# A change to a kernel

A Trainium2 kernel in Tile. Each change is traced through the code before it is run; then its result is given, and at the end why.

## The inputs

From the reference program:

~~~python
D_MODEL = 1024
BATCH = 1
SEQ = 1024
DEPTH = 1
N_META = 16
GRID_W = 64
EXPAND = 2
D_MIX = EXPAND * D_MODEL
GLA_WIDTH = D_MIX // 2
GLA_HEADS = 4
GLA_DV = GLA_WIDTH // GLA_HEADS
GLA_DK = GLA_DV // 2
GLA_KEY_WIDTH = GLA_HEADS * GLA_DK
GLA_GATE_RANK = 16
GLA_TAU = 16.0
GLA_CHUNK = 64
NA_WIDTH = D_MIX - GLA_WIDTH
NA_HEAD_DIM = 64
NA_HEADS = NA_WIDTH // NA_HEAD_DIM
NA_WIN_H_MAX = 8
NA_WIN_W = 16
RMS_EPS = 1e-6
IN_SPLIT_WIDTHS = (GLA_KEY_WIDTH, GLA_KEY_WIDTH, GLA_WIDTH, GLA_GATE_RANK, GLA_GATE_RANK, GLA_WIDTH,
                   NA_WIDTH, NA_WIDTH, NA_WIDTH, NA_WIDTH)
D_IN_PROJ = sum(IN_SPLIT_WIDTHS)
kernel_name = "hybrid_gla_natten_meta_encoder"
_drawn_inputs = setup_inputs
def setup_inputs(seed: int = 0) -> dict:
    key = jax.random.key(seed)
    ks = jax.random.split(key, 16)
    f32 = jnp.float32
    nrm = lambda k, s, sc: jax.random.normal(k, s, f32) * sc
    return {
        "x": nrm(ks[0], (BATCH, SEQ, D_MODEL), 1.0),
        "meta_tokens": nrm(ks[1], (N_META, D_MODEL), 1.0),
        "norm_g": 1.0 + nrm(ks[2], (DEPTH, D_MODEL), 0.02),
        "w_in": nrm(ks[3], (DEPTH, D_MODEL, D_IN_PROJ), D_MODEL ** -0.5),
        "w_decay_fwd": nrm(ks[4], (DEPTH, GLA_GATE_RANK, GLA_KEY_WIDTH), GLA_GATE_RANK ** -0.5),
        "b_decay_fwd": nrm(ks[5], (DEPTH, GLA_KEY_WIDTH), 0.1),
        "w_decay_bwd": nrm(ks[6], (DEPTH, GLA_GATE_RANK, GLA_KEY_WIDTH), GLA_GATE_RANK ** -0.5),
        "b_decay_bwd": nrm(ks[7], (DEPTH, GLA_KEY_WIDTH), 0.1),
        "gla_out_norm_g": 1.0 + nrm(ks[8], (DEPTH, GLA_DV), 0.02),
        "q_norm_g": 1.0 + nrm(ks[9], (DEPTH, NA_HEAD_DIM), 0.02),
        "k_norm_g": 1.0 + nrm(ks[10], (DEPTH, NA_HEAD_DIM), 0.02),
        "rpb": nrm(ks[11], (DEPTH, NA_HEADS, 2 * NA_WIN_H_MAX - 1, 2 * NA_WIN_W - 1), 0.02),
        "meta_bias": nrm(ks[12], (DEPTH, NA_HEADS, N_META), 0.02),
        "w_out": nrm(ks[13], (DEPTH, D_MIX, D_MODEL), D_MIX ** -0.5),
    }
def setup_inputs(seed=0):
    import zlib
    import numpy as np
    out = dict(_drawn_inputs(seed))
    spreads = {}
    factors = {'norm_g': 3.417,
     'b_decay_fwd': 4.758,
     'b_decay_bwd': 4.898,
     'gla_out_norm_g': 7.612,
     'q_norm_g': 8.0,
     'k_norm_g': 8.0,
     'rpb': 8.0,
     'meta_bias': 8.0}
    for name, (base, spread) in spreads.items():
        noise = np.random.default_rng([zlib.crc32(name.encode()), seed]).standard_normal(out[name].shape)
        drawn = base * np.exp(spread * noise) if base else spread * noise
        out[name] = __import__('jax').numpy.asarray(drawn.astype(out[name].dtype))
    for name, factor in factors.items():
        out[name] = (out[name] * factor).astype(out[name].dtype)
    return out
~~~

## The kernel

This version passes the check below. Parts that the changes do not touch are left out, as marked.

~~~python
import heapq
from contextlib import ExitStack
import concourse.bass as bass
import concourse.tile as tile
from concourse import mybir
from concourse._compat import with_exitstack
F32 = mybir.dt.float32
F32R = mybir.dt.float32r
U32 = mybir.dt.uint32
AF = mybir.ActivationFunctionType
OP = mybir.AluOpType
AX = mybir.AxisListType
# ... lines 13 to 16 left out
NKB = 8
# ... lines 18 to 22 left out
class Sched:
    def __init__(self):
        self.pe = 0.0
        self.heap = []
# ... lines 27 to 33 stand in the diff
            if not state:
                state.append(1)
                fn()
        self.n += 1
        heapq.heappush(self.heap, (self.pe + ns, self.n, once))
        return once
    def adv(self, ns):
        self.pe += ns
        while self.heap and self.heap[0][0] <= self.pe:
            heapq.heappop(self.heap)[2]()
    def flush(self):
        while self.heap:
            heapq.heappop(self.heap)[2]()
    def step_filler(self):
        if self.filler is None:
            return False
        try:
            c = next(self.filler)
        except StopIteration:
# ... lines 53 to 83 stand in the diff
    tc: tile.TileContext,
    x: bass.AP,
    xp: bass.AP,
    meta: bass.AP,
# ... lines 88 to 105 left out
):
    nc = tc.nc
    pe, dve, act, pool, sp = nc.tensor, nc.vector, nc.scalar, nc.gpsimd, nc.sync
    S = Sched()
    ctx.enter_context(tc.manual_schedule())
    def f32(ap):
        return ap.bitcast(F32)
    psum = ctx.enter_context(tc.tile_pool(name="psum", bufs=2, space=PSUM))
    dram = ctx.enter_context(tc.tile_pool(name="dram", bufs=1, space=DRAM))
    con = ctx.enter_context(tc.tile_pool(name="con", bufs=1))
    wp = ctx.enter_context(tc.tile_pool(name="wp", bufs=NW))
    shr = ctx.enter_context(tc.tile_pool(name="shr", bufs=4))
    upool_cm = tc.tile_pool(name="upool", bufs=1, side="right")
# ... lines 119 to 121 left out
    def ps_tile(tag, name, bufs):
        return psum.tile([128, 512], F32, tag=tag, name=name, bufs=bufs)
    ident = con.tile([128, 128], F32, name="ident")
# ... lines 125 to 133 left out
        pieces.extend((key, i, a) for i, a in enumerate(aps))
# ... lines 135 to 143 left out
    split = {}
# ... lines 145 to 151 left out
    def piece_split(j):
        if j < len(pieces):
            n = pieces[j][2].shape[1]
            wh = wp.tile([128, 512], F32R, tag="wh", name=f"wh{j}")
            wl = wp.tile([128, 512], F32R, tag="wl", name=f"wl{j}")
            r = raw.pop(j)
            if j % 2 == 0:
                act.activation(wh[:, :n], r[:, :n], AF.Copy)
                pool.tensor_tensor(wl[:, :n], r[:, :n], f32(wh[:, :n]), OP.subtract)
            else:
                dve.tensor_copy(wh[:, :n], r[:, :n])
                dve.tensor_tensor(wl[:, :n], r[:, :n], f32(wh[:, :n]), OP.subtract)
            split[(pieces[j][0], pieces[j][1])] = (wh, wl)
            piece_dma(j + NRAW)
    nsplit = [0]
    def pump():
        piece_split(nsplit[0])
        nsplit[0] += 1
    uh = upool.tile([128, NKB, 1024], F32R, name="uh")
    ul = upool.tile([128, NKB, 1024], F32R, name="ul")
    um = upool.tile([128, NKB, 48], F32R, name="um")
# ... lines 173 to 177 left out
    xt = {}
    def x_load(b, q):
        t = zt_tile(f"x{b}")
        if b == 8:
            q.dma_start(t[:16], meta)
        else:
            q.dma_start(t, xp[b])
        xt[b] = t
    sp.dma_start(gbc, normg)
    x_load(8, act)
    x_load(0, sp)
    for j in range(NRAW):
        piece_dma(j)
    act.dma_start(ident, c_ident)
    act.dma_start(qkg_t, qkg)
# ... lines 193 to 201 stand in the diff
        act.activation(j0[:n], t[:n, :512], AF.Square, accum_out=st[:n, 0:1])
        act.activation(j1[:n], t[:n, 512:], AF.Square, accum_out=st[:n, 1:2])
# ... lines 204 to 209 stand in the diff
                k = 4 * half + kk
                pe.transpose(pt[:, kk * n : kk * n + n], t[:n, k * 128 : k * 128 + 128], ident[:n, :n])
            src = pt[:, : 4 * n].rearrange("p (k n) -> p k n", k=4)
            ks = slice(4 * half, 4 * half + 4)
            if b == 8:
                act.activation(um[:, ks, 0:16], src, AF.Copy)
                dve.tensor_tensor(um[:, ks, 32:48], src, f32(um[:, ks, 0:16]), OP.subtract)
            else:
                cs = slice(b * 128, b * 128 + 128)
                act.activation(uh[:, ks, cs], src, AF.Copy)
                dve.tensor_tensor(ul[:, ks, cs], src, f32(uh[:, ks, cs]), OP.subtract)
        S.adv(900)
    def mm3(ps, ah, al, bh, bl, start, stop):
        pe.matmul(ps, ah, bh, start=start, stop=False)
        pe.matmul(ps, ah, bl, start=False, stop=False)
        pe.matmul(ps, al, bh, start=False, stop=stop)
    def natural(key, b, c0, c1, pump_last=False):
        ps = ps_tile("pd", f"pn_{key[0]}{key[1]}_{b}", 2)
        cs = slice(b * 128, b * 128 + 128)
        for k in range(NKB):
            while (key, k) not in split:
                pump()
            wh, wl = split[(key, k)]
            mm3(ps[:, : c1 - c0], uh[:, k, cs], ul[:, k, cs], wh[:, c0:c1], wl[:, c0:c1], k == 0, k == NKB - 1)
            if pump_last:
                pump()
            yield 3 * (c1 - c0) / 2.4
        return ps
    def transposed(key, half, c0, pump_last=False):
        ps = ps_tile("pd", f"pz_{key[0]}{key[1]}_{c0}_{half}", 2)
        ts = slice(half * 512, half * 512 + 512)
        for k in range(NKB):
            while (key, k) not in split:
                pump()
            wh, wl = split[(key, k)]
# ... lines 245 to 250 left out
    def meta_natural(key, c0, c1):
        ps = ps_tile("pd", f"pm_{key[0]}{key[1]}", 2)
        for k in range(NKB):
            while (key, k) not in split:
                pump()
            wh, wl = split[(key, k)]
# ... lines 257 to 270 left out
    nap = na_stack.enter_context(tc.tile_pool(name="nap", bufs=1))
# ... lines 272 to 278 left out
    def na_static():
        for a in range(2):
            pool.memset(f32(K1[a][:, 8, :]), 0.0)
            pool.memset(f32(K2[a][64 * a : 64 * a + 64, 8, :]), 0.0)
        pool.memset(V0, 0.0)
        pool.memset(f32(MB), 0.0)
        for b0, b1 in ((0, 5), (5, 9)):
            st = zt_tile(f"mask{b0}")
            n = (b1 - b0) * BLK
            for a in range(2):
                act.dma_start(st[64 * a : 64 * a + 64, :n], c_mask[:, b0 * BLK : b1 * BLK])
            sv = st[:, :n].rearrange("p (b t) -> p b t", t=BLK)
            dve.tensor_copy(K2[0][64:128, b0:b1], sv[64:128])
            dve.tensor_copy(K2[1][0:64, b0:b1], sv[0:64])
        ho = zt_tile("hot")
        for a in range(2):
            act.dma_start(ho[64 * a : 64 * a + 64, 0:512], c_hot)
        for e in range(2):
            es = slice(256 * e, 256 * e + 256)
            dve.tensor_copy(Q2[0][e][64:128], ho[64:128, es])
            dve.tensor_copy(Q2[1][e][0:64], ho[0:64, es])
        mb = zt_tile("mb")
        act.dma_start(mb[:, 0:576], mbias)
        mbv = mb[:, 0:576].rearrange("p (h m) -> p h m", h=16)
        for lo in (0, 64):
            dve.tensor_copy(MB[lo : lo + 16], mbv[lo : lo + 16])
        mh = shr.tile([128, 1024], F32R, tag="zt", name="mh", bufs=3)
        mhv = mh[:, 0:576].rearrange("p (h m) -> p h m", h=16)
        for lo in (32, 96):
            dve.tensor_copy(mhv[lo : lo + 32], mbv[lo : lo + 32])
            dve.tensor_tensor(MB[lo : lo + 32], mbv[lo : lo + 32], f32(mhv[lo : lo + 32]), OP.subtract)
    nat, vnat, kvm = {}, {}, {}
    def dense_na(p):
        key = ("na", p)
        vn = nap.tile([128, 8, 128], F32, tag="vnat", name=f"vnat{p}")
        vnat[p] = vn
        nat[p] = []
        def tile_evac(ps, b):
            sq = nap.tile([128, 256], F32, tag="sq", name=f"sq{p}_{b}", bufs=2)
            ss = nap.tile([128, 4], F32, tag="ss", name=f"ss{p}_{b}", bufs=2)
            act.activation(sq, ps[:, 0:256], AF.Square)
            act.activation(vn[:, b, :], ps[:, 256:384], AF.Copy)
            dve.tensor_reduce(ss, sq.rearrange("p (a d) -> p a d", a=4), AX.X, OP.add)
            rstd(ss, ss, 1.0 / 64, 4)
            def fin():
                qk = nap.tile([128, 256], F32, tag="nat", name=f"nat{p}_{b}", bufs=12)
                dve.tensor_tensor(
                    qk.rearrange("p (a d) -> p a d", a=4),
                    ps[:, 0:256].rearrange("p (a d) -> p a d", a=4),
                    ss[:, :, None].to_broadcast([128, 4, 64]),
                    OP.mult,
# ... lines 330 to 346 stand in the diff
        sm = nap.tile([16, 2], F32, tag="kvs", name=f"kvs{p}", bufs=1)
        act.activation(tmp, ps[32:48, 0:256], AF.Copy)
        dve.tensor_tensor(kv, ps[0:16, 0:256], tmp, OP.add)
        act.activation(tmp[:, 0:128], kv[:, 0:128], AF.Square)
        dve.tensor_reduce(sm, tmp[:, 0:128].rearrange("p (a d) -> p a d", a=2), AX.X, OP.add)
        rstd(sm, sm, 1.0 / 64, 2)
        def fin_m():
            dve.tensor_tensor(
                kv[:, 0:128].rearrange("p (a d) -> p a d", a=2),
                kv[:, 0:128].rearrange("p (a d) -> p a d", a=2),
                sm[:, :, None].to_broadcast([16, 2, 64]),
                OP.mult,
# ... lines 359 to 371 stand in the diff
        sp.dma_start(V0[0:32], vn[0:32])
        sp.dma_start(V0[36:92], vn[32:88])
        sp.dma_start(V1[4:100], vn[32:128])
        for g in range(4):
            for b in (g, g + 4):
                sp.dma_start(V0[32:36, b], kv[4 * g : 4 * g + 4, 128:256])
                sp.dma_start(V1[0:4, b], kv[4 * g : 4 * g + 4, 128:256])
        for b, g in ((2, 3), (7, 0)):
            sp.dma_start(V0[124:128, b], kv[4 * g : 4 * g + 4, 128:256])
            sp.dma_start(V1[100:104, b], kv[4 * g : 4 * g + 4, 128:256])
        pm = ps_tile("pt", f"kmt{p}", 1)
        pe.transpose(pm[:, 0:16], kv[:, 0:128], ident[:16, :16])
        dve.tensor_scalar(
            kmr[:, 0:32].rearrange("p (a m) -> p a m", a=2),
            pm[:, None, 0:16].to_broadcast([128, 2, 16]),
            gk_t, None, OP.mult,
        )
        dve.tensor_scalar(kmr[:, 32:36], pm[:, 0:4], gk_t, None, OP.mult)
        km = kmr.rearrange("p (b m) -> p b m", b=9)
        for a in range(2):
            r = slice(64 * a, 64 * a + 64)
            o = slice(64 - 64 * a, 128 - 64 * a)
            ms = slice(MSLOT, MSLOT + 4)
            dve.tensor_copy(K1[a][r, :, ms], km[r])
            dve.tensor_tensor(K2[a][r, :, ms], km[r], f32(K1[a][r, :, ms]), OP.subtract)
# ... lines 397 to 403 stand in the diff
            bs = slice(4 * hb, 4 * hb + 4)
            for a in range(2):
                r = slice(64 * a, 64 * a + 64)
                for d0, s0, n in ((0, 0, 32), (36, 32, 96)):
                    act.activation(K1[a][r, bs, d0 : d0 + n], src[r, :, s0 : s0 + n], AF.Copy, scale=gk_t[r])
                    dve.scalar_tensor_tensor(
                        K2[a][r, bs, d0 : d0 + n], src[r, :, s0 : s0 + n], gk_t[r],
                        f32(K1[a][r, bs, d0 : d0 + n]), OP.mult, OP.subtract,
                    )
                o = slice(64 - 64 * a, 128 - 64 * a)
# ... lines 414 to 421 stand in the diff
        for bb in range(2):
            pe.transpose(pt[:, bb * 128 : bb * 128 + 128], nat[p][2 * i + bb][:, 0:128], ident)
        src = pt[:, 0:256].rearrange("p (b r c) -> p b r c", b=2, r=16, c=8)
        def v(ap):
            return ap.rearrange("p (r b c) -> p b r c", r=16, b=2, c=8)
        for a in range(2):
# ... lines 428 to 430 left out
            q1 = nap.tile([128, 256], F32R, tag=f"Q1_{a}", name=f"Q1_{p}{a}{i}", bufs=2)
            act.activation(v(q2[r]), src[r], AF.Copy)
            dve.tensor_tensor(v(q1[o]), src[r], v(f32(q2[r])), OP.subtract)
            pool.tensor_scalar(q1[r], f32(q2[r]), 1.0, 0.0, OP.mult, OP.add)
            Q1[a] = (q1, q2)
    wt = {}
    def wt_load(head):
        if head < 16:
            t = nap.tile([128, 808], F32, tag="wt", name=f"wt{head}", bufs=3)
            sp.dma_start(t, wtab[head])
            wt[head] = t
    def chunks(i, R):
        w = 92 if R == 0 else 100
        if i in (0, 3):
            tail = 128 if R == 0 else 104
            return [(0, w), (w, w), (2 * w, tail)]
        return [(c * w, w) for c in range(4)]
    def qk(p, i, R, a):
        sb = START_BLOCK[i]
        w, k0 = (92, 0) if R == 0 else (100, 32)
        ps = ps_tile("ps", f"s{p}{i}{R}{a}", 2)
        q1, q2 = Q1[a]
        qs = slice(R * 128, R * 128 + 128)
        dst = ps[:, 0 : 4 * w].rearrange("p (b t) -> p b t", b=4)
# ... lines 455 to 475 stand in the diff
                off = (92 if i == 0 else 0) if R == 0 else 404 + (100 if i == 0 else 0)
                dve.tensor_tensor_reduce(
# ... lines 478 to 499 stand in the diff
                t = nap.tile([128, 512], F32, tag="PT", name=f"PT{p}{i}{R}{a}", bufs=3)
                w = ch[0][1]
                act.activation(t[:w, 0:256], pp[:w, 0:256], AF.Copy)
                w = ch[2][1]
                e = 128 * len(ch)
                dve.tensor_copy(t[:w, 256:e], pp[:w, 256:e])
                PT.append(t)
            return PT
        def pv(u, PT):
            i, R = u
            ch = chunks(i, R)
            if i % 2 == 0 and R == 0:
                po[0] = ps_tile("po", f"po{p}{i}", 1)
            u4 = (i % 2) * 2 + R
            V = V0 if R == 0 else V1
            for c, (c0, w) in enumerate(ch):
# ... lines 516 to 522 left out
            if u4 == 3:
# ... lines 524 to 526 left out
                dve.tensor_tensor(gv, po[0].rearrange("p (i r c) -> p i r c", i=2, r=16, c=16), gv, OP.mult)
                if i == 3:
                    sp.dma_start(o_scr[8 + p], g)
        for s in range(len(units) + 1):
            PT = None
            if prev is not None:
                PT = transposes(*prev)
                pu = prev[0]
                yield ("w", 107 * 2 * len(chunks(*pu)))
            if s < len(units):
                prev = (units[s], *softmax(units[s]))
                yield ("w", 620)
                i, R = units[s]
                if R == 1 and i < 3:
                    q_prep(p, i + 1)
# ... lines 542 to 554 stand in the diff
    G = {}
    def dense_gz(h):
        key = ("gz", h)
        q = zt_tile(f"gq{h}", gpool[0] if h % 2 else None)
        k = zt_tile(f"gk{h}", gpool[0] if h % 2 else None)
        for half in range(2):
            ps = yield from transposed(key, half, 0)
            act.activation(
                seq_view(q)[:, 4 * half : 4 * half + 4],
                ps.rearrange("p (b r c) -> p b r c", b=4, r=16, c=8), AF.Copy, scale=128.0 ** -0.5,
            )
        ps = ps_tile("pd", f"pkm{h}", 2)
        for kk in range(NKB):
            wh, wl = split[(key, kk)]
            pe.matmul(ps[:, 0:48], wh[:, 128:256], um[:, kk, :], start=kk == 0, stop=False)
            pe.matmul(ps[:, 0:16], wl[:, 128:256], um[:, kk, 0:16], start=False, stop=kk == NKB - 1)
            yield 214
        km = shr.tile([128, 32], F32, tag="gkm", name=f"gkm{h}", bufs=2)
        act.activation(km[:, 16:32], ps[:, 32:48], AF.Copy)
        dve.tensor_tensor(km[:, 0:16], ps[:, 0:16], km[:, 16:32], OP.add)
        kmT_g[h] = km
        for half in range(2):
            ps = yield from transposed(key, half, 128, pump_last=half == 1)
            gate_evac(ps, k, half)
        gz[h] = (q, k)
        S.done.add(("gz", h))
        yield 0
    rst = shr.tile([128, 9, 32], F32, tag="rst", name="rst", bufs=1)
    def r_prep():
        RS = G["RS"]
        pool.memset(f32(RS[96:128]), 0.0)
        for b in range(9):
            n = 16 if b == 8 else 128
            pt = ps_tile("pt", f"rt{b}", 1)
            pe.transpose(pt[:32, :n], rst[:n, b], ident[:n, :n])
            if b == 8:
                d = [RS[32 * j : 32 * j + 32, 1024:1040] for j in range(3)]
                s = pt[:32, :16]
            else:
                d = [seq_view(RS[32 * j : 32 * j + 32, 0:1024])[:, b] for j in range(3)]
                s = pt[:32, :128].rearrange("p (r c) -> p r c", r=16)
            act.activation(d[0], s, AF.Copy)
            dve.tensor_tensor(d[1], s, f32(d[0]), OP.subtract)
            act.activation(d[2], s, AF.Copy)
            yield ("w", 107)
            yield ("gap", 800)
    def gv_tile(h, name):
        if h == 0:
            return nap.tile([128, 256], F32, tag="nat", name=name, bufs=12)
        return gpool[0].tile([128, 256], F32, tag="gvst", name=name, bufs=2)
    def dense_gv(h):
        key = ("gv", h)
        n = 288 if h == 0 else 256
        ps = yield from meta_natural(key, 0, n)
        vm = shr.tile([16, 256], F32, tag="gvm", name=f"gvm{h}", bufs=2)
# ... lines 610 to 623 left out
        S.defer(1600, lambda: S.done.add(("gv", h)))
        yield 0
    def dense_gg(h):
        key = ("gg", h)
        g = gpool[0].tile([128, 2, 1024], F32, tag="gt", name=f"gt{h}")
        for f in range(2):
            for half in range(2):
                ps = yield from transposed(key, half, 128 * f, pump_last=f == 1 and half == 1)
# ... lines 632 to 634 left out
        S.done.add(("gg", h))
        yield 0
    def gla_static():
        gp = gpool[0]
        G["wd"] = [gp.tile([128, 512], F32R, name=f"wd{d}") for d in range(2)]
        G["RS"] = gp.tile([128, 1040], F32R, name="RS")
        G["bd"] = gp.tile([128, 2, 4], F32, name="bd")
        G["gn"] = gp.tile([128, 256], F32, name="gn")
        G["tri"] = gp.tile([128, 2, 128], F32, name="tri")
        G["ones"] = gp.tile([128, 128], F32, name="ones")
        sp.dma_start(G["bd"], bdec)
        sp.dma_start(G["gn"], gng)
        sp.dma_start(G["tri"], c_tri)
        pool.memset(G["ones"], 1.0)
        for d in range(2):
            st = gp.tile([128, 1024], F32, tag="ga", name=f"wdst{d}", bufs=2)
            for j in range(3):
                sp.dma_start(st[32 * j : 32 * j + 32, 0:512], wdec[d])
            w = G["wd"][d]
            pool.memset(f32(w[96:128]), 0.0)
            dve.tensor_copy(w[0:96], st[0:96, 0:512])
# ... lines 656 to 661 stand in the diff
        yield ("need", ("gv", h))
        q, k = gz[h]
        km, vm = kmT_g[h], vm_g[h]
        RS, wd, bd, ones = G["RS"], G["wd"], G["bd"], G["ones"]
# ... lines 666 to 688 stand in the diff
                if d == 1:
                    s_in, s_out = s_in[:, ::-1], s_out[:, ::-1]
                dve.tensor_tensor_scan(s_out, ones, s_in, 0.0, OP.mult, OP.add)
# ... lines 692 to 737 stand in the diff
            pt = ps_tile("pt", f"pk{h}{d}{n}", 1)
            pe.transpose(pt[:, 0:128], Ks[d][:, ns], ident)
            kn = gp.tile([128, 128], F32, tag="kn", name=f"kn{h}{d}{n}", bufs=3)
            act.activation(kn, pt[:, 0:128], AF.Copy)
            def u():
                ps = ps_tile("pp", f"pu{h}{d}{n}", 2)
                pe.matmul(ps[:, 0:256], kn, v[:, n], start=True, stop=True)
                return ps
            return u
        nxt = state(1, 7)
# ... lines 748 to 754 stand in the diff
            yield ("w", 540)
            if n < 7:
                T = gp.tile([128, 256], F32, tag="tb", name=f"tb{h}{n}", bufs=2)
                dve.tensor_tensor(T, ps[:, 0:256], SB[:, n], OP.add)
# ... lines 759 to 767 stand in the diff
            act.activation(on, po[:, 0:256], AF.Square, accum_out=st[:, 0:1])
            rstd(st[:, 1:2], st[:, 0:1], 1.0 / 256, 1)
            def p1():
                dve.scalar_tensor_tensor(on, po[:, 0:256], st[:, 1:2], G["gn"], OP.mult, OP.mult)
            def p2():
                f1()
                pt = ps_tile("pt", f"po{h}{n}t", 1)
                for f in range(2):
                    pe.transpose(pt[:, f * 128 : f * 128 + 128], on[:, f * 128 : f * 128 + 128], ident)
                og = gp.tile([128, 2, 128], F32, tag="og", name=f"og{h}{n}", bufs=2)
                dve.tensor_tensor(
                    og, pt[:, 0:256].rearrange("p (f t) -> p f t", f=2), gt[:, :, n * 128 : n * 128 + 128], OP.mult
                )
                sp.dma_start(o_scr[2 * h : 2 * h + 2, :, n * 128 : n * 128 + 128].rearrange("f p t -> p f t"), og)
            f1 = S.defer(1500, p1)
            return f1, S.defer(2500, p2)
        pend = None
        for n in range(8):
            ns = slice(n * 128, n * 128 + 128)
            u = state(0, n) if n < 7 else None
            pa = ps_tile("ps", f"pa{h}{n}", 2)
            for d in range(2):
                pe.matmul(pa[:, d * 128 : d * 128 + 128], Ks[d][:, ns], Qs[d][:, ns], start=True, stop=True)
            at = gp.tile([128, 128], F32, tag="at", name=f"at{h}{n}", bufs=2)
            dve.tensor_tensor(at, pa[:, 128:256], G["tri"][:, 0], OP.mult)
            dve.copy_predicated(at, G["tri"][:, 1].bitcast(U32), pa[:, 0:128])
# ... lines 794 to 796 left out
            po = ps_tile("po", f"po{h}{n}", 1)
            pe.matmul(po[:, 0:256], Qs[0][:, ns], SF, start=True, stop=False)
            if n < 7:
                pe.matmul(po[:, 0:256], Qs[1][:, ns], SB[:, n], start=False, stop=False)
            if u is not None:
                ps = u()
                T = gp.tile([128, 256], F32, tag="tb", name=f"tf{h}{n}", bufs=2)
                dve.tensor_tensor(T, ps[:, 0:256], SF, OP.add)
                SF = gp.tile([128, 256], F32, tag="tf", name=f"sf{h}{n}", bufs=2)
                dve.tensor_scalar(SF, T, cs[0][:, n + 1 : n + 2], None, OP.mult)
            yield ("w", 1290)
            pe.matmul(po[:, 0:256], at, v[:, n], start=False, stop=True)
            if pend is not None:
# ... lines 810 to 859 stand in the diff
        yield from dense_gz(0)
# ... lines 861 to 898 stand in the diff
    "x", "xp", "meta", "normg", "w_na", "w_gz", "w_gv0", "w_gv", "w_gg", "w_o", "wdec", "bdec",
    "gng", "qkg", "wtab", "mbias", "c_mask", "c_hot", "c_ident", "c_tri",
]
def _layout(i):
# ... lines 903 to 912 left out
    gq, gk, gv, rf, rb, gg, nq, nk, nv, ng = np.split(
# ... lines 914 to 923 left out
    L["w_gg"] = np.stack([gg[:, :, 256 * h : 256 * h + 256] for h in range(4)])
    L["w_o"] = a["w_out"][0].reshape(16, 128, 2, 512).transpose(0, 2, 1, 3)
    wd = np.zeros((2, 32, 512), f4)
    wd[0, 0:16] = a["w_decay_fwd"][0]
    wd[1, 16:32] = a["w_decay_bwd"][0]
    L["wdec"] = wd
# ... lines 930 to 1001 left out
~~~

## The check

Each version is built for the chip and then run in the instruction-level simulator with its race detector on. The run must end, and the outputs must be finite and agree with the reference within bounds. A version can fail by a data race, a semaphore race, a deadlock, NaN or inf, wrong values, a read of memory that it has not written, or a refusal by the build. The simulator fills memory that was never written with NaN and refuses most reads of bytes that still belong to an earlier tile. Tile gives a tile its slot at its first write; tiles of one tag take their slots in the order in which the code first writes them, while other ready work may be reordered; a deadlock over slots is found when the kernel is built.

## Change 1, to the kernel above

~~~diff
--- before.py
+++ after.py
@@ -27,7 +27,7 @@
         self.n = 0
         self.filler = None
         self.done = set()
-        self.debt = 0.0
+        self.fill = 0.0
     def defer(self, ns, fn):
         state = []
         def once():
@@ -53,31 +53,28 @@
             self.filler = None
             return False
         self.adv(c)
-        self.debt -= c
+        self.fill += c
         return True
     def until(self, key):
         while key not in self.done:
             if not self.step_filler():
                 self.flush()
                 assert key in self.done, key
-    def run(self, main, ratio):
+    def run(self, main):
         for kind, val in main:
             if kind == "w":
                 self.adv(val)
-                self.debt += val * ratio
-                while self.debt > 0 and self.step_filler():
-                    pass
-                self.debt = min(self.debt, 0.0)
             elif kind == "gap":
                 t = self.pe + val
                 while self.pe < t and self.step_filler():
                     pass
                 if self.pe < t:
                     self.adv(t - self.pe)
+            elif kind == "to":
+                while self.fill < val and self.step_filler():
+                    pass
             elif kind == "need":
                 self.until(val)
-            elif kind == "ratio":
-                ratio = val
 @with_exitstack
 def kernel_body(
     ctx: ExitStack,
@@ -193,9 +190,9 @@
     dve.tensor_tensor(gk_t, qkg_t[:, 0:1], qkg_t[:, 1:2], OP.mult)
     dve.tensor_scalar(gk_t, gk_t, 0.125, None, OP.mult)
     pool.memset(f32(um[:, :, 16:32]), 0.0)
-    def u_prep(b):
+    def u_vec(b):
         n = 16 if b == 8 else 128
-        t = xt.pop(b)
+        t = xt[b]
         j0 = ps_tile("ps", f"j0_{b}", 2)
         j1 = ps_tile("ps", f"j1_{b}", 2)
         st = shr.tile([128, 4], F32, tag="ust", name=f"ust{b}", bufs=2)
@@ -204,6 +201,9 @@
         dve.tensor_tensor(st[:n, 2:3], st[:n, 0:1], st[:n, 1:2], OP.add)
         rstd(st[:n, 3:4], st[:n, 2:3], 1.0 / 1024, 1)
         dve.scalar_tensor_tensor(t[:n], t[:n], st[:n, 3:4], gbc[:n], OP.mult, OP.mult)
+    def u_pe(b):
+        n = 16 if b == 8 else 128
+        t = xt.pop(b)
         for half in range(2):
             pt = ps_tile("pp", f"upt{b}_{half}", 2)
             for kk in range(4):
@@ -330,17 +330,6 @@
                 )
                 nat[p].append(qk)
             S.defer(2200, fin)
-        for b in range(8):
-            if p == 0:
-                u_prep(b)
-                if b + 2 < 8:
-                    x_load(b + 2, sp)
-            ps = yield from natural(key, b, 0, 384)
-            tile_evac(ps, b)
-        if p == 0:
-            na_static()
-            wt_load(0)
-            wt_load(1)
         ps = yield from meta_natural(key, 128, 384)
         kv = nap.tile([16, 256], F32, tag="kvm", name=f"kvm{p}", bufs=1)
         tmp = nap.tile([16, 256], F32, tag="kvt", name=f"kvt{p}", bufs=1)
@@ -359,13 +348,27 @@
             )
         S.defer(2200, fin_m)
         kvm[p] = kv
+        for b in range(8):
+            if p == 0:
+                if b + 1 < 8:
+                    u_vec(b + 1)
+                if b == 7:
+                    na_static()
+                    wt_load(0)
+                    wt_load(1)
+            ps = yield from natural(key, b, 0, 384)
+            tile_evac(ps, b)
+            if p == 0 and b + 1 < 8:
+                u_pe(b + 1)
+                if b + 3 < 8:
+                    x_load(b + 3, sp)
+        S.defer(3500, lambda: S.done.add(("nat", p)))
         g = zt_tile(f"ng{p}")
         zt[("ng", p)] = g
         for half in range(2):
             ps = yield from transposed(key, half, 384, pump_last=half == 1)
             gate_evac(ps, g, half)
         act.activation(g, g, AF.Silu)
-        S.defer(4000, lambda: S.done.add(("na", p)))
         yield 0
     def k_prep(p):
         vn, kv = vnat[p], kvm[p]
@@ -397,7 +400,7 @@
             dve.tensor_copy(K2[a][o, :, ms], f32(MB[o, 2 * p + a]).rearrange("p (b m) -> p b m", b=9))
         yield ("w", 110)
         for hb in range(2):
-            pt = ps_tile("pt", f"kt{p}_{hb}", 1)
+            pt = ps_tile("pp", f"kt{p}_{hb}", 2)
             for bb in range(4):
                 pe.transpose(pt[:, bb * 128 : bb * 128 + 128], nat[p][4 * hb + bb][:, 128:256], ident)
             src = pt.rearrange("p (b t) -> p b t", b=4)
@@ -414,8 +417,6 @@
                 e0, e1 = 4 * hb, 4 * hb + 4 + hb
                 pool.tensor_scalar(K1[a][o, e0:e1], f32(K1[a][r, e0:e1]), 1.0, 0.0, OP.mult, OP.add)
             yield ("w", 430)
-            if hb == 0:
-                yield ("gap", 2500)
     Q1 = {}
     def q_prep(p, i):
         pt = ps_tile("pt", f"qt{p}_{i}", 1)
@@ -455,21 +456,26 @@
         pe.matmul(dst, q1[:, qs], K1[a][:, sb : sb + 4, k0 : k0 + w], start=True, stop=False)
         pe.matmul(dst, q2[:, qs], K2[a][:, sb : sb + 4, k0 : k0 + w], start=False, stop=True)
         return ps
+    NAT_NS = 8 * 3 * NKB * 160.0 + 2 * NKB * 107.0
+    GATE_NS = 2 * NKB * 648.0
+    GLA_NS = 4 * NKB * 648.0 + NKB * 214.0 + 2 * NKB * 120.0 + 8 * 3 * NKB * 120.0
     def attn(p):
-        yield ("need", ("na", p))
+        yield ("need", ("nat", p))
         yield from k_prep(p)
         q_prep(p, 0)
         yield ("w", 220)
-        yield ("gap", 3500)
+        yield ("gap", 5500)
         units = [(i, R) for i in range(4) for R in range(2)]
         prev = None
         po = {}
+        f0 = S.fill
+        f1 = (p + 1) * (NAT_NS + GATE_NS) + (NAT_NS if p < 7 else GLA_NS - 9000.0)
         def softmax(u):
             i, R = u
-            n = chunks(i, R)[-1]
-            n = n[0] + n[1]
+            n = sum(chunks(i, R)[-1])
             mx = nap.tile([128, 4], F32, tag="mx", name=f"mx{p}{i}{R}", bufs=2)
-            Ps, ss = [], []
+            sm = nap.tile([128, 4], F32, tag="sm", name=f"sm{p}{i}{R}", bufs=2)
+            Ps, norms = [], []
             for a in range(2):
                 ps = qk(p, i, R, a)
                 P = nap.tile([128, 400], F32, tag="P", name=f"P{p}{i}{R}{a}", bufs=4)
@@ -478,22 +484,23 @@
                     P[:, :n], ps[:, :n], wt[2 * p + a][:, off : off + n],
                     1.0, -3.0e38, OP.add, OP.max, mx[:, a : a + 1],
                 )
+                dve.tensor_scalar(mx[:, 2 + a : 3 + a], mx[:, a : a + 1], -1.0, None, OP.mult)
+                act.activation(P[:, :n], P[:, :n], AF.Exp, bias=mx[:, 2 + a : 3 + a], accum_out=sm[:, a : a + 1])
                 Ps.append(P)
-            pool.tensor_scalar(mx[:, 2:4], mx[:, 0:2], -1.0, 0.0, OP.mult, OP.add)
-            sm = nap.tile([128, 4], F32, tag="sm", name=f"sm{p}{i}{R}", bufs=2)
-            for a in range(2):
-                act.activation(Ps[a][:, :n], Ps[a][:, :n], AF.Exp, bias=mx[:, 2 + a : 3 + a], accum_out=sm[:, a : a + 1])
-            def norm():
-                dve.reciprocal(sm[:, 2:4], sm[:, 0:2])
-                for a in range(2):
-                    pool.tensor_scalar(Ps[a][:, :n], Ps[a][:, :n], sm[:, 2 + a : 3 + a], 0.0, OP.mult, OP.add)
-            return Ps, S.defer(2600, norm)
+            def norm(a):
+                dve.reciprocal(sm[:, 2 + a : 3 + a], sm[:, a : a + 1])
+                r = sm[:, 2 + a : 3 + a]
+                if a == 0:
+                    dve.tensor_scalar(Ps[a][:, :n], Ps[a][:, :n], r, None, OP.mult)
+                else:
+                    pool.tensor_scalar(Ps[a][:, :n], Ps[a][:, :n], r, 0.0, OP.mult, OP.add)
+            return Ps, [S.defer(1500, lambda: norm(0)), S.defer(2100, lambda: norm(1))]
         def transposes(u, Ps, norm):
-            norm()
             i, R = u
             ch = chunks(i, R)
             PT = []
             for a in range(2):
+                norm[a]()
                 pp = ps_tile("pp", f"pp{p}{i}{R}{a}", 2)
                 for c, (c0, w) in enumerate(ch):
                     pe.transpose(pp[:w, c * 128 : c * 128 + 128], Ps[a][:, c0 : c0 + w], ident)
@@ -542,13 +549,15 @@
                     yield ("w", 220)
                 if s == 2:
                     wt_load(2 * p + 2)
+                t0, t1 = (f0 + (f1 - f0) * (s + x) / 8 for x in (0.35, 1.0))
+                yield ("to", t0)
             else:
-                prev = None
+                yield ("gap", 1500)
             if PT is not None:
-                yield ("gap", 800)
                 pv(pu, PT)
                 yield ("w", 356 * len(chunks(*pu)))
-            yield ("gap", 1200)
+            if s < len(units):
+                yield ("to", t1)
         wt_load(2 * p + 3)
     gz, vm_g, kmT_g, gts = {}, {}, {}, {}
     gpool, opool = [None], [None]
@@ -656,6 +665,8 @@
             dve.tensor_copy(st[64:96, 512:1024], f32(w[64:96]))
             dve.tensor_tensor(w[64:96], st[64:96, 0:512], st[64:96, 512:1024], OP.subtract)
     T16 = 1.0 / 16.0
+    GG_NS = 4 * NKB * 648.0
+    SEG_NS = [GG_NS + GLA_NS] * 3 + [GG_NS + 2 * 16 * 4 * 648.0]
     def gla(h):
         gp = gpool[0]
         yield ("need", ("gz", h))
@@ -666,23 +677,26 @@
         v = gp.tile([128, 8, 256], F32, tag="v", name=f"v{h}")
         sp.dma_start(v, v_scr[h].rearrange("(n p) d -> p n d", p=128))
         hs = slice(h * 128, h * 128 + 128)
-        Qs, Ks, cs = [None, None], [None, None], [None, None]
+        Qs, Ks, cs, am = [None, None], [None, None], [None, None], [None, None]
+        mt = gp.tile([128, 64], F32, tag="mt", name=f"mt{h}")
+        ma, mm_, mg = mt[:, 0:16], mt[:, 16:32], mt[:, 32:48]
         def logsig(ps, d, a, m, n):
             act.activation(a, ps[:, :n], AF.Abs, bias=bd[:, d, h : h + 1])
             dve.tensor_scalar(m, ps[:, :n], bd[:, d, h : h + 1], 0.0, OP.add, OP.min)
-        sf0 = gp.tile([128, 256], F32, tag="tf", name=f"sm{h}", bufs=2)
-        for d in (1, 0):
+        def decay_pe(d):
             a = gp.tile([128, 1024], F32, tag="ga", name=f"ga{h}{d}", bufs=2)
-            m = gp.tile([128, 1024], F32, tag="ga", name=f"gm{h}{d}", bufs=2)
+            m = gp.tile([128, 1024], F32, tag="gm", name=f"gm{h}{d}", bufs=2)
+            am[d] = (a, m)
             for half in range(2):
                 ps = ps_tile("ps", f"pdec{h}{d}{half}", 2)
                 es = slice(half * 512, half * 512 + 512)
                 pe.matmul(ps, wd[d][:, hs], RS[:, es], start=True, stop=True)
                 logsig(ps, d, a[:, es], m[:, es], 512)
-            yield ("w", 440)
             act.activation(a, a, AF.Exp, scale=-1.0)
             act.activation(a, a, AF.Ln, bias=1.0)
             pool.tensor_tensor(m, m, a, OP.subtract)
+        def decay_scan(d):
+            a, m = am[d]
             for n in range(8):
                 ns = slice(n * 128, n * 128 + 128)
                 s_in, s_out = m[:, ns], a[:, ns]
@@ -692,46 +706,41 @@
             av = a.rearrange("p (n t) -> p n t", n=8)
             mv = m.rearrange("p (n t) -> p n t", n=8)
             mid, last = (63, 127) if d == 0 else (64, 0)
+            dve.tensor_tensor(mv, av, av[:, :, mid : mid + 1].to_broadcast([128, 8, 128]), OP.subtract)
             c = gp.tile([128, 8], F32, tag=f"c{d}", name=f"c{h}{d}")
             dve.tensor_copy(c, av[:, :, mid])
             if d == 0:
-                dve.tensor_tensor(c[:, 1:8], c[:, 1:8], av[:, 0:7, last], OP.add)
-                dve.tensor_tensor(c[:, 1:8], c[:, 1:8], av[:, 0:7, mid], OP.subtract)
+                dve.tensor_tensor(c[:, 1:8], c[:, 1:8], mv[:, 0:7, last], OP.add)
             else:
-                dve.tensor_tensor(c[:, 0:7], c[:, 0:7], av[:, 1:8, last], OP.add)
-                dve.tensor_tensor(c[:, 0:7], c[:, 0:7], av[:, 1:8, mid], OP.subtract)
+                dve.tensor_tensor(c[:, 0:7], c[:, 0:7], mv[:, 1:8, last], OP.add)
             act.activation(c, c, AF.Exp, scale=T16)
-            dve.tensor_tensor(mv, av, av[:, :, mid : mid + 1].to_broadcast([128, 8, 128]), OP.subtract)
-            Q = gp.tile([128, 1024], F32, tag=f"Qd{d}", name=f"Qd{h}{d}")
-            K = gp.tile([128, 1024], F32, tag=f"Kd{d}", name=f"Kd{h}{d}")
-            act.activation(K, m, AF.Exp, scale=-T16)
-            dve.tensor_tensor(K, K, k, OP.mult)
-            act.activation(Q, m, AF.Exp, scale=T16)
-            pool.tensor_tensor(Q, Q, q, OP.mult)
-            Qs[d], Ks[d], cs[d] = Q, K, c
-            if d == 0:
-                mt = gp.tile([128, 64], F32, tag="mt", name=f"mt{h}")
-                ps = ps_tile("ps", f"pdm{h}", 2)
-                pe.matmul(ps[:, 0:16], wd[0][:, hs], RS[:, 1024:1040], start=True, stop=True)
-                ma, mm_, mg = mt[:, 0:16], mt[:, 16:32], mt[:, 32:48]
-                logsig(ps, 0, ma, mm_, 16)
-                act.activation(ma, ma, AF.Exp, scale=-1.0)
-                act.activation(ma, ma, AF.Ln, bias=1.0)
-                dve.tensor_tensor(mm_, mm_, ma, OP.subtract)
-                dve.tensor_tensor_scan(mg, ones[:, 0:16], mm_, 0.0, OP.mult, OP.add)
-                dve.tensor_scalar(mt[:, 48:49], mg[:, 15:16], T16, None, OP.mult)
-                act.activation(ma, mg, AF.Exp, scale=-T16, bias=mt[:, 48:49])
-                dve.tensor_tensor(ma, ma, km[:, 0:16], OP.mult)
-                yield ("gap", 4000)
-                pt = ps_tile("pt", f"pkt{h}", 1)
-                pe.transpose(pt[:16, 0:128], ma, ident)
-                kn = gp.tile([16, 128], F32, tag="kmn", name=f"kmn{h}")
-                act.activation(kn, pt[:16, 0:128], AF.Copy)
-                yield ("gap", 1000)
-                ps = ps_tile("ps", f"pum{h}", 2)
-                pe.matmul(ps[:, 0:256], kn, vm, start=True, stop=True)
-                dve.tensor_scalar(sf0, ps[:, 0:256], c[:, 0:1], None, OP.mult)
-            yield ("gap", 6000 if d == 1 else 2000)
+            act.activation(a, m, AF.Exp, scale=T16)
+            act.activation(m, m, AF.Exp, scale=-T16)
+            Qs[d], Ks[d], cs[d] = a, m, c
+        def decay_mul(d):
+            dve.tensor_tensor(Ks[d], Ks[d], k, OP.mult)
+            pool.tensor_tensor(Qs[d], Qs[d], q, OP.mult)
+        pm = ps_tile("pt", f"pdm{h}", 1)
+        pe.matmul(pm[:, 0:16], wd[0][:, hs], RS[:, 1024:1040], start=True, stop=True)
+        decay_pe(1)
+        yield ("w", 540)
+        logsig(pm, 0, ma, mm_, 16)
+        act.activation(ma, ma, AF.Exp, scale=-1.0)
+        act.activation(ma, ma, AF.Ln, bias=1.0)
+        decay_pe(0)
+        yield ("w", 440)
+        yield ("gap", 4000)
+        decay_scan(1)
+        dve.tensor_tensor(mm_, mm_, ma, OP.subtract)
+        dve.tensor_tensor_scan(mg, ones[:, 0:16], mm_, 0.0, OP.mult, OP.add)
+        dve.tensor_scalar(mt[:, 48:49], mg[:, 15:16], T16, None, OP.mult)
+        act.activation(ma, mg, AF.Exp, scale=-T16, bias=mt[:, 48:49])
+        yield ("gap", 4500)
+        decay_mul(1)
+        dve.tensor_tensor(ma, ma, km[:, 0:16], OP.mult)
+        decay_scan(0)
+        yield ("gap", 3000)
+        sf0 = gp.tile([128, 256], F32, tag="tf", name=f"sm{h}", bufs=2)
         SB = gp.tile([128, 8, 256], F32, tag="SB", name=f"SB{h}")
         def state(d, n):
             ns = slice(n * 128, n * 128 + 128)
@@ -748,7 +757,7 @@
         yield ("w", 107)
         for n in range(7, 0, -1):
             u = nxt
-            yield ("gap", 700)
+            yield ("gap", 900)
             if n > 1:
                 nxt = state(1, n - 1)
             ps = u()
@@ -759,9 +768,22 @@
                 dve.tensor_scalar(SB[:, n - 1], T, cs[1][:, n - 1 : n], None, OP.mult)
             else:
                 dve.tensor_scalar(SB[:, n - 1], ps[:, 0:256], cs[1][:, n - 1 : n], None, OP.mult)
+            if n == 6:
+                pt = ps_tile("pt", f"pkt{h}", 1)
+                pe.transpose(pt[:16, 0:128], ma, ident)
+                kn_m = gp.tile([16, 128], F32, tag="kmn", name=f"kmn{h}")
+                act.activation(kn_m, pt[:16, 0:128], AF.Copy)
+            if n == 5:
+                decay_mul(0)
+            if n == 4:
+                ps = ps_tile("ps", f"pum{h}", 2)
+                pe.matmul(ps[:, 0:256], kn_m, vm, start=True, stop=True)
+                dve.tensor_scalar(sf0, ps[:, 0:256], cs[0][:, 0:1], None, OP.mult)
         yield ("need", ("gg", h))
         SF = sf0
         gt = gts[h]
+        f1 = S.fill
+        f2 = sum(SEG_NS[: h + 1]) - 1000.0
         def post(n, po):
             st = gp.tile([128, 2], F32, tag="post", name=f"post{h}{n}", bufs=2)
             on = gp.tile([128, 256], F32, tag="on", name=f"on{h}{n}", bufs=2)
@@ -810,50 +832,61 @@
                 pend[1]()
             pend = post(n, po)
             yield ("w", 650)
-            yield ("gap", 1500)
+            yield ("to", f1 + (f2 - f1) * (n + 1) / 8)
         pend[1]()
-    def out_proj(groups):
+    def out_proj():
         op = opool[0]
-        acc = G["acc"]
-        for g in groups:
-            key = ("o", g)
-            oh, ol = {}, {}
-            def load(n):
+        acc = op.tile([128, 8, 1024], F32, name="acc")
+        steps = [(g, n) for g in (2, 3, 0, 1) for n in range(8)]
+        ld, oh, ol = {}, {}, {}
+        def load(j):
+            if j < len(steps):
+                g, n = steps[j]
                 t = op.tile([128, 4, 128], F32, tag="oin", name=f"oin{g}_{n}", bufs=3)
                 sp.dma_start(t, o_scr[4 * g : 4 * g + 4, :, n * 128 : n * 128 + 128].rearrange("f p t -> p f t"))
-                return t
-            def halves(n, t):
-                oh[n] = op.tile([128, 4, 128], F32R, tag="oh", name=f"oh{g}_{n}", bufs=3)
-                ol[n] = op.tile([128, 4, 128], F32R, tag="ol", name=f"ol{g}_{n}", bufs=3)
-                act.activation(oh[n], t, AF.Copy)
-                dve.tensor_tensor(ol[n], t, f32(oh[n]), OP.subtract)
-            ld = {0: load(0), 1: load(1)}
-            halves(0, ld.pop(0))
-            for n in range(8):
-                if n + 2 < 8:
-                    ld[n + 2] = load(n + 2)
-                if n + 1 < 8:
-                    halves(n + 1, ld.pop(n + 1))
-                for f in range(2):
-                    ps = ps_tile("pd", f"pout{g}_{n}_{f}", 2)
-                    for k in range(4):
-                        i = 2 * k + f
-                        while (key, i) not in split:
-                            pump()
-                        wh, wl = split[(key, i)]
-                        mm3(ps, oh[n][:, k], ol[n][:, k], wh, wl, k == 0, k == 3)
-                        if n == 7 and f == 1:
-                            pump()
-                            pump()
-                        yield 648
-                    a = acc[:, n, f * 512 : f * 512 + 512]
-                    dve.tensor_tensor(a, a, ps, OP.add)
-                    if g == 1:
-                        sp.dma_start(out[n * 128 : n * 128 + 128, f * 512 : f * 512 + 512], a)
-    u_prep(8)
+                ld[j] = t
+                if j < 8:
+                    sp.dma_start(acc[:, n], x[n * 128 : n * 128 + 128])
+        def halves(j):
+            if j < len(steps):
+                g, n = steps[j]
+                t = ld.pop(j)
+                oh[j] = op.tile([128, 4, 128], F32R, tag="oh", name=f"oh{g}_{n}", bufs=3)
+                ol[j] = op.tile([128, 4, 128], F32R, tag="ol", name=f"ol{g}_{n}", bufs=3)
+                act.activation(oh[j], t, AF.Copy)
+                dve.tensor_tensor(ol[j], t, f32(oh[j]), OP.subtract)
+        load(0)
+        load(1)
+        load(2)
+        halves(0)
+        for j, (g, n) in enumerate(steps):
+            key = ("o", g)
+            halves(j + 1)
+            load(j + 3)
+            for f in range(2):
+                ps = ps_tile("pd", f"pout{g}_{n}_{f}", 2)
+                for k in range(4):
+                    i = 2 * k + f
+                    while (key, i) not in split:
+                        pump()
+                    wh, wl = split[(key, i)]
+                    mm3(ps, oh[j][:, k], ol[j][:, k], wh, wl, k == 0, k == 3)
+                    if n == 7 and f == 1:
+                        pump()
+                        pump()
+                    yield 648
+                a = acc[:, n, f * 512 : f * 512 + 512]
+                dve.tensor_tensor(a, a, ps, OP.add)
+                if g == 1:
+                    sp.dma_start(out[n * 128 : n * 128 + 128, f * 512 : f * 512 + 512], a)
+    u_vec(8)
+    u_pe(8)
     x_load(1, act)
+    u_vec(0)
     for _ in range(NW):
         pump()
+    u_pe(0)
+    x_load(2, sp)
     def fill_na():
         for p in range(NPAIR):
             yield from dense_na(p)
@@ -861,38 +894,32 @@
         yield from dense_gv(0)
     S.filler = fill_na()
     for p in range(NPAIR):
-        S.run(attn(p), 1.6)
+        S.run(attn(p))
     S.until(("gv", 0))
     S.flush()
     na_stack.close()
     gstack = ExitStack()
     gpool[0] = gstack.enter_context(tc.tile_pool(name="gp", bufs=1))
     gla_static()
+    ostack = ExitStack()
     def fill_gla():
         for h in range(4):
             yield from dense_gg(h)
             if h < 3:
                 yield from dense_gz(h + 1)
                 yield from dense_gv(h + 1)
+        upool_cm.__exit__(None, None, None)
+        opool[0] = ostack.enter_context(tc.tile_pool(name="op", bufs=1, side="right"))
+        yield from out_proj()
+    S.fill = 0.0
     S.filler = fill_gla()
-    S.run(r_prep(), 2.0)
-    for h in range(3):
-        S.run(gla(h), 2.0)
-    S.until(("gg", 3))
+    S.run(r_prep())
+    for h in range(4):
+        S.run(gla(h))
     S.flush()
-    upool_cm.__exit__(None, None, None)
-    ostack = ExitStack()
-    opool[0] = ostack.enter_context(tc.tile_pool(name="op", bufs=1, side="right"))
-    G["acc"] = opool[0].tile([128, 8, 1024], F32, name="acc")
-    for n in range(8):
-        sp.dma_start(G["acc"][:, n], x[n * 128 : n * 128 + 128])
-    S.filler = out_proj((2, 3))
-    S.run(gla(3), 2.0)
     while S.step_filler():
         pass
     S.flush()
-    for c in out_proj((0, 1)):
-        S.adv(c)
     gstack.close()
     ostack.close()
 _INS = [
~~~

### Trace

1. Diff, in order.
 - `Sched`: `debt` becomes `fill`; `run` loses `ratio` and gains `"to"`, stepping the filler until `S.fill` reaches a value.
 - `u_prep` splits into `u_vec` (tag `ps`, `xt[b]`) and `u_pe` (tag `pp`, `xt.pop`).
 - `dense_na`: meta first, x prep one block ahead, `na_static` at b == 7, key `("nat", p)` set before the gate.
 - `k_prep`: tag `pt` to `pp`, a gap dropped.
 - `attn`: per-head max, exp and norm; `"to"` targets.
 - `gla`: `Qd`/`Kd` tags gone, tag `gm` added, decay split in three, meta state moved into the backward loop, `"to"` targets.
 - `out_proj`: one generator over groups 2, 3, 0, 1, run as filler behind `gla(3)`; `acc` and pool `op` made there.

2. Start-up order. Does each x block exist before use? `x_load` covers 8, 0, 1, 2 before the filler; `x_load(b + 3)` follows at the end of block b. Trip b = 0: `u_vec(1)` reads x1, already loaded, then `u_pe(1)` and x3. Trip b = 4: `u_vec(5)` reads x5, loaded at b = 2; x7 follows. Trip b = 6: `u_vec(7)`, `u_pe(7)`. `natural(key, b)` reads columns that `u_pe(b)` wrote one trip earlier; the meta product reads `um` from `u_pe(8)`. The tag `zt` has `bufs=3` where the code prints it; after x0, x1, x2 each x_load(b + 3) follows a `u_pe` that finishes an older tile. At b = 7 no x tile is live, so the mask tiles can cycle. Each write has its earlier reader already emitted.

3. Meta first. `kvm`, `kvt` and `kvs` have `bufs=1`, and `kvm{p+1}` is now written before the natural blocks of p+1. Can that precede `k_prep(p)`? `attn(p-1)` stops its last `"to"` near the end of the natural part of p, then takes `("gap", 1500)`. `("nat", p)` appears 3500 ns after that part. The gate of p is priced at 2·8·648 = 10368 ns, so `k_prep(p)` starts inside it and all of its printed reads of `kv` and `vn` precede its first `yield`. `vnat{p+1}` comes later still. `fin` waits 2200 against 3500, so `nat[p]` holds eight tiles. That closes the early release.

4. The gate is no longer part of what attention needs. Is `zt[("ng", p)]` filled when `u4 == 3` uses it? That is unit 3, consumed at s = 4. `NAT_NS` = 30720 + 1712 = 32432. From f0, roughly 9000 ns or more into the gate by then, to f1, about 33000 remain; at the end of s = 3 half of it, some 16500, has run. The gate is long finished, Silu included. For p = 7, f1 carries `GLA_NS - 9000.0` = 38408, so the same holds.

5. `nat`, 12 slots. Pair p+1 takes four free slots, then slots of pair p's tiles 0 to 3. Those are last read by `q_prep(p, 0)`, before the units, and `q_prep(p, 1)`, at s = 1, when the filler is barely past the gate. No slot waits on a later reader.

6. Softmax. `mx[:, 2 + a]` is written by VectorE, then read as a ScalarE bias; `sm[:, a]` is written by that Exp and read in `norm(a)`. `transposes` calls `norm[a]()` before its PE reads; `once` makes it idempotent. `P` with four slots holds two units. Engines here touch SBUF only; `pool.tensor_scalar` has no PSUM operand, which the Trainium skill's PSUM page forbids for GpSimd. The generator's `x` stays local to the expression. `k_prep` in `pp` uses two slots, the earlier `pp` tiles having emitted readers.

7. GLA decay algebra. `mv = av - mid` is taken before `c`, so `c[1:8] + mv[0:7, last]` equals the old add and subtract. `a` becomes exp(T16·m) after its readers, then `m` is exponentiated in place; `Qs` = a, `Ks` = m, multiplied by q and k. d = 1 is multiplied before `state(1, 7)`; d = 0 at n == 5, before `state(0, n)`. `ma` is multiplied by km before the n == 6 transpose, `kn_m` is written there and read at n == 4, where `sf0` is written, before `SF = sf0`. `pm` in the one `pt` slot is read by `logsig` before any printed `pt` writer; the previous head's `pend[1]()` has run. Space drops: four 4 KiB tags leave, two 4 KiB slots of `gm` arrive.

8. Targets against real work. `GLA_NS` prices natural gv at 3·120 per step, which fits 288 columns; heads 1 to 3 have n = 256, 320 ns if the omitted call passes n. Then 64·40 = 2560 is overpriced per segment, and about 213 for meta. Does the filler enter `dense_gg(h + 1)` early, and write the single `gt` slot while head h still reads it? By h = 2 the overshoot is about 3·2773 - 1000 = 7319 ns, and the first gate evacuation needs eight steps, 5184 ns. So gt3 is written about 2135 ns before f2.

9. Follow that through. A segment is 68144 ns; gaps eat about 20000, leaving near 6000 per n. The last `"to"` therefore starts near f2 - 6000, after `post(7)`. Its p2, the last reader of gt2, is deferred 2500, of which `("w", 650)` is spent, so it fires about 1850 to 2500 ns into the filler, near f2 - 4000. The gt3 write comes after it. Heads 0 and 1 overshoot about 1773 and 4546, short of the evacuation. The slot wait points only backwards.

10. `out_proj` as filler. Does it load `o_scr[4:8]` before head 3 stores it? Groups 2 and 3 are rows 8 to 15, group 0 is heads 0 and 1, group 1 begins at step 24, loaded at j = 21. The target for h = 3 allows 16 steps plus the drift, about 17.4 steps, hence loads up to step 20, group 0. The remaining steps run after `S.run(gla(3))` and `pend[1]()`. `oin`: `halves(j + 1)` precedes `load(j + 3)`, leaving j+1, j+2, j+3 in three slots. `acc[:, n]` is loaded for j < 8, before the add of step j. `op` opens after `upool` closes and after gg(3); its tags total 32 + 18 KiB against 65.5 KiB freed.

11. Weighing. No printed line reads before its writer or waits on a later one. The riskiest new access is the filler's write of `gt{h+1}`, and next the loads of `o_scr[4:8]`; the first is closed by p2 firing inside the last `"to"`, the second by group order and the h = 3 target. Omitted evacuation lines leave some doubt. The forecast is a pass.

Verdict before the run: it passes the check (chance of passing: 80 in 100).

### Result

The version passed the check.

## Why change 1 passed

A near version deadlocked:

~~~text
DeadlockException: Deadlock detected!
Tile gt1_8769 (needed by I-8827, InstActivation from kernel.py::265) is waiting for a slot of tag 'gt' of pool 'gp' (bufs=1); all of that tag's slots are held by gt0_7772.
Tile pz_gg1_128_0_8869 (needed by I-8870, InstMatmult from kernel.py::223) is waiting for a slot of tag 'pd' of pool 'psum' (bufs=2); all of that tag's slots are held by pz_gg1_0_0_8770, pz_gg1_0_1_8828.
If the tiles on a line above must be live at the same time, raise bufs= for their tag or give some of them another tag.
  line 1026, in kernel: with tile.TileContext(nc) as tc:
~~~

From that version to this one:

~~~diff
--- before.py
+++ after.py
@@ -672,5 +672,4 @@
         yield ("need", ("gz", h))
         yield ("need", ("gv", h))
-        f0 = S.fill
         q, k = gz[h]
         km, vm = kmT_g[h], vm_g[h]
@@ -785,5 +784,5 @@
         gt = gts[h]
         f1 = S.fill
-        f2 = f0 + SEG_NS[h]
+        f2 = sum(SEG_NS[: h + 1]) - 1000.0
         def post(n, po):
             st = gp.tile([128, 2], F32, tag="post", name=f"post{h}{n}", bufs=2)
~~~

The place that could break is the single slot of tag `gt`. While `gla(h)` reads `gts[h]`, the filler runs ahead, and `dense_gg(h + 1)` writes `gt{h+1}`. Under `tc.manual_schedule()` no slot wait may need a reader that is written later on the waiting engine or that waits for work that is. The message reports a wait that breaks this rule: `gt1_8769` waits for a slot held by `gt0_7772`.

The line that keeps it right is `f2 = sum(SEG_NS[: h + 1]) - 1000.0`, a target counted from `S.fill = 0.0`.

The near version used `f0 + SEG_NS[h]`, with `f0 = S.fill` read after `r_prep`. Its nine `("gap", 800)` yields had already stepped the filler: at 648 ns a step, two steps each, about 11664 ns. The target became about 79808, while `gv(1)` ends near 65371 on 256 columns. The gate evacuation of `gt1` needs eight steps, 5184 ns, so it came about 9250 ns before that target, earlier than `p2` of block 7, the last reader of `gt0`. The `pd` line follows: `pz_gg1_0_0` and `pz_gg1_0_1` stay held behind that evacuation.

Now the target for head 0 is 67144, about 1773 ns into `gg(1)`. Head 2 drifts to about 7319, yet `p2` fires inside the last `"to"` first. These counts rest on omitted lines in `transposed`, `meta_natural`, `dense_gg` and `dense_gv`; the deadlock itself is printed.

On a chip. No chip run of this version is shown, and a pass in the simulator leaves that open.

The trace in hindsight. One sentence of step 6 is false as written: "Engines here touch SBUF only". In `softmax` VectorE reads the PSUM tile `ps` through `ps[:, :n]`, and in `transposes` TensorE writes `pp` in PSUM; only the `mx`, `sm` and `norm` lines stay in SBUF. The rest of step 6 does not depend on it. Steps 8 and 9 decided it: they named `gt`, priced a segment at 68144, found drifts of about 1773, 4546 and 7319, and placed `p2` of block 7 before the `gt3` write. Step 8 assumed 256 columns in the left-out part of `dense_gv` and guessed "about 213 for meta"; steps 4 and 8 also rest on the omitted yield of `transposed`. Step 2 took the `zt` count from `mh`. The pass settles that no slot cycle exists in the order as built, `gt` included, that the `o_scr[4:8]` loads get stored data, and that the omitted evacuations do no damage in the simulator.

To carry over. When a filler generator is paced by a running total, check where that total starts and what already advanced it, then count how far the last target carries the filler into the next writer of a one-slot tag before the current tile's last reader is emitted.
